# A change to a kernel

A Trainium2 kernel in raw Bass. Each change is traced through the code before it is run; then its result is given, and at the end why.

## The inputs

From the reference program:

~~~python
D_MODEL = 1024
BATCH = 1
SEQ = 256
DEPTH = 2
N_MEM = 256
HEAD_DIM = 64
SWA_HEADS = 8
SWA_KV_HEADS = 2
SWA_GROUP = SWA_HEADS // SWA_KV_HEADS
WINDOW = 128
SB_HEADS = 8
SB_BLOCK = 128
HGRN_HEAD_DIM = 128
HGRN_HEADS = D_MODEL // HGRN_HEAD_DIM
HGRN_CHUNK = 32
XA_HEADS = 4
XA_HEAD_DIM = D_MODEL // XA_HEADS
D_FF = 128 * ((8 * D_MODEL // 3 + 127) // 128)
CONV_WIDTH = 3
ROPE_THETA = 10000.0
EPS = 1e-6
N_EVEN = (DEPTH + 1) // 2
N_ODD = DEPTH // 2
SWA_Q_W = SWA_HEADS * HEAD_DIM
SWA_KV_W = SWA_KV_HEADS * HEAD_DIM
SB_W = SB_HEADS * HEAD_DIM
AB_IN = SWA_Q_W + 2 * SWA_KV_W + 3 * SB_W
AB_OUT = SWA_Q_W + SB_W
N_MIXERS = 2
POOL_WINDOWS = (2, 4, 8, 16)
POOL_GROUPS = len(POOL_WINDOWS)
POOL_GROUP_DIM = D_MODEL // POOL_GROUPS
N_HEADS = 16
N_KV_GROUPS = 4
HEADS_PER_GROUP = N_HEADS // N_KV_GROUPS
HEAD_DIM_2 = D_MODEL // N_HEADS
Q_DIM = N_HEADS * HEAD_DIM_2
KV_DIM = N_KV_GROUPS * HEAD_DIM_2
N_BRANCHES = 3
CMP_STRIDE = 16
CMP_BLOCK = 2 * CMP_STRIDE
def setup_inputs(seed=0):
    out = dict(first_inputs(seed))
    for name, value in second_inputs(seed + 1).items():
        if name != "x":
            out[name + "_2"] = value
    return out
def setup_inputs(seed=0):
    import zlib
    import numpy as np
    out = dict(_drawn_inputs(seed))
    spreads = {}
    factors = {'norm_cross': 8.0,
     'norm_mem': 5.31,
     'swa_q_norm': 5.954,
     'swa_k_norm': 7.579,
     'hgrn_o_norm': 3.441,
     'xa_q_norm': 8.0,
     'xa_k_norm': 7.681,
     'nsa_pe_k_2': 23.017,
     'nsa_pe_v_2': 3.737,
     'swa_sinks': 8.0}
    for name, (base, spread) in spreads.items():
        noise = np.random.default_rng([zlib.crc32(name.encode()), seed]).standard_normal(out[name].shape)
        drawn = base * np.exp(spread * noise) if base else spread * noise
        out[name] = __import__('jax').numpy.asarray(drawn.astype(out[name].dtype))
    for name, factor in factors.items():
        out[name] = (out[name] * factor).astype(out[name].dtype)
    return out
~~~

## The kernel

This version passes the check below. Parts that the changes do not touch are left out, as marked.

~~~python
from contextlib import ExitStack
import concourse.bass as bass
import numpy as np
from concourse import mybir
F32 = mybir.dt.float32
F32R = mybir.dt.float32r
I32 = mybir.dt.int32
U32 = mybir.dt.uint32
ALU = mybir.AluOpType
ACT = mybir.ActivationFunctionType
AX = mybir.AxisListType.X
P = 128
T = 256
D = 1024
NB = D // P
BLK = T
SLOT = 16 * P
QUARTERS = 4
BANKS = 3
RAWS = 6
DEPTH = 4
# ... lines 22 to 61 left out
PHASES, PER_EXPERT, SLOTS = plan()
ARENA = 53184
FIRST = SLOTS - 8 * PER_EXPERT
# ... lines 65 to 84 left out
def build(nc, stream, x_in, mem_in, pos_in, params, consts, stage_consts, w1_in, out):
    ctx = ExitStack()
    with ctx:
# ... lines 88 to 98 left out
        def sem(name):
            return ctx.enter_context(nc.semaphore(name))
# ... lines 101 to 108 left out
        hf = sb("hf", NB * BLK)
        rstd = sb("rstd", BLK)
# ... lines 111 to 128 left out
        ps = ctx.enter_context(nc.psum_tensor("ps", [P, 8, 512], F32))
        assert used[0] <= nc.sbuf_base, (used[0], nc.sbuf_base)
        def C(name, a=0, n=None):
            at, size = CONST[name]
            return const[:, at + a:at + (size if n is None else a + n)]
        def R(name, a=0, n=1):
            return par[:, PARAM[name][0] + a:PARAM[name][0] + a + n]
        def W(block, n=1):
            return work[:, block * BLK:(block + n) * BLK]
        def Wc(col, n):
            return work[:, col:col + n]
        def xb(b, n=1):
            return x[:, b * BLK:(b + n) * BLK]
# ... lines 142 to 149 left out
        banks_drained = sem("banks_drained")
# ... lines 151 to 153 left out
        acc_drained = sem("acc_drained")
        dve_step = sem("dve_step")
# ... lines 156 to 169 left out
        squares_ready = sem("squares_ready")
        squares_folded = sem("squares_folded")
        x_folded = sem("x_folded")
        key_squares_folded = sem("key_squares_folded")
        sums_ready = sem("sums_ready")
        rstd_ready = sem("rstd_ready")
# ... lines 176 to 182 stand in the diff
        pool_added = sem("pool_added")
        pool_first = sem("pool_first")
# ... lines 185 to 302 left out
        def past_last(e, part, s):
            return e == EXPERTS - 1 and part == 1 and s + DEPTH >= PHASES["moe_down1"].n
        slot_weight = lambda e: small[:, 480 + e:481 + e]
        FEW_GATE = 48 * BLK
# ... lines 307 to 313 stand in the diff
        NSA_SLOTS = (4, 5, 0, 1, 2, 3, 6, 8, 7, 9)
# ... lines 315 to 347 left out
        HI_AT = {0: 0, 2: 1, 3: 2, 4: 3, "hg": 4, 6: 5, 7: 6, "pool": 7, "ln0": 8, "ln1": 9}
        SCALED_AT = {2: 0, 3: 1, "hg": 2, 6: 3, 7: 4, "ln": 5}
        HG_RSTD = 448
# ... lines 351 to 457 left out
        def _(pool):
            def split_lo(g, e=0, odd=0):
                pool.wait_ge(hi_ready, e * PER_EXPERT + (g + 1))
                nc.gpsimd.tensor_tensor(wlo[g % RAWS][:, :], raw[g % RAWS][:, :], whi[hi_at(g, odd)][:, :].bitcast(F32),
                                        ALU.subtract).then_inc(lo_ready[g % RAWS], 1)
# ... lines 463 to 475 left out
        def _(act):
            chain = [0]
            def link(ins):
                chain[0] += 1
                ins.then_inc(act_step, 1)
                act.wait_ge(act_step, chain[0])
            def split_hi(g, e=0, odd=0):
                act.wait_ge(raw_loaded[g % RAWS], e * (16 * PER_EXPERT // RAWS) + 16 * (g // RAWS + 1))
                if g >= DEPTH:
                    act.wait_ge(slot_used, e * PER_EXPERT + (g - DEPTH + 1))
                nc.scalar.activation(whi[hi_at(g, odd)][:, :], raw[g % RAWS][:, :], ACT.Copy).then_inc(hi_ready, 1)
            def split_phase(name, then=None):
                ph = PHASES[name]
                for s in range(ph.n):
                    split_hi(ph.g + s + DEPTH)
                    if then is not None and s in then:
                        then[s]()
            def load_log_exp():
                act.preload_act_table_set("natural_log_exp_and_others")
            def norm_act(n, count, eps):
                act.wait_ge(sums_ready, n + 1)
                link(nc.scalar.activation(rstd[:, :], ps[:, 7, 0:BLK], ACT.Ln, scale=1.0 / count, bias=eps_ap(eps)))
                nc.scalar.activation(rstd[:, :], rstd[:, :], ACT.Exp, scale=-0.5).then_inc(rstd_ready, 1)
            def round_quarter(c, src):
                nc.scalar.activation(hh[:, c * 512:(c + 1) * 512], src[:, c * 512:(c + 1) * 512], ACT.Copy).then_inc(hi_done, 1)
            def rms_act(n):
                norm_act(n, D, 1e-6)
                for c in range(QUARTERS):
                    act.wait_ge(norm_scaled, QUARTERS * SCALED_AT[n] + c + 1)
                    round_quarter(c, hf)
            def round_gained(c, at):
                for b in (2 * c, 2 * c + 1):
                    ins = nc.scalar.activation(hh[:, b * BLK:(b + 1) * BLK], xb(b), ACT.Copy, scale=R("norm_mix", at + b))
# ... lines 509 to 520 stand in the diff
                    ins.then_inc(done, 1)
                for c in range(QUARTERS):
                    act.wait_ge(norm_scaled, QUARTERS * (SCALED_AT["ln"] + i) + c + 1)
                    if last:
# ... lines 525 to 536 stand in the diff
                act.wait_ge(negmax_ready, u + 1)
                probs, s0 = PROBS[u % 3], STATS[u % 3]
                if kind == "swa":
                    nc.scalar.activation(small[:, s0 + 12:s0 + 16], small[:, s0 + 8:s0 + 12], ACT.Exp)
                for h in range(4):
                    ins = nc.scalar.activation(probs[:, h * 256:h * 256 + nk], scores[:, h],
                                               ACT.Exp, scale=1.0 if kind == "nsa" else score_scale(kind), bias=small[:, s0 + h:s0 + h + 1],
# ... lines 544 to 563 left out
            def ffn_act(layer, conv, before_last=None):
                for i in range(4):
                    ph = PHASES[f"ffn{layer}_{i}"]
                    if ph.kind == "down":
# ... lines 568 to 573 stand in the diff
                        if conv:
                            gate = Wc(512 * ((ph.g + s) % BANKS), BLK)
                            act.wait_ge(banks_drained, ph.e + s + 1)
                            nc.scalar.activation(gate, gate, ACT.Silu).then_inc(gate_act, 1)
                        else:
                            silu_gate(ph, s)
                        split_hi(ph.g + s + DEPTH)
                    if i == 2:
                        load_log_exp()
# ... lines 583 to 589 left out
            def xa_act(layer, before):
# ... lines 591 to 594 left out
                def mem_squares():
                    act.wait_ge(mem_loaded, 16 * (layer + 1))
                    for c in range(QUARTERS):
                        nc.scalar.activation(hf[:, c * 512:(c + 1) * 512], W(24 + 2 * c, 2), ACT.Square).then_inc(squares_ready, 1)
                mem_squares()
                split_phase(before, {1: lambda: norm_act(layer * 4 + 1, D, 1e-6)})
                def key_squares():
                    act.wait_ge(banks_drained, kv.e + 4)
                    nc.scalar.activation(W(32, 8), W(0, 8), ACT.Square).then_inc(xa_key_squares, 1)
                def head_rstd_of(n, block, bank, banks_read):
# ... lines 605 to 607 left out
                    nc.scalar.activation(r, r, ACT.Exp, scale=-0.5).then_inc(xa_rstd, 1)
# ... lines 609 to 690 left out
            def log_decays():
# ... lines 692 to 694 left out
                for h in range(8):
                    ins = nc.scalar.activation(HG_D[0][:, h * BLK:(h + 1) * BLK], W(8 + h), ACT.Ln,
                                               scale=small[:, 440 + h:441 + h], bias=small[:, 432 + h:433 + h])
# ... lines 698 to 708 left out
            for s in range(hg.n):
                if s in (9, 11):
# ... lines 711 to 714 left out
                    for tt in range(2):
                        nc.scalar.activation(hg_values[:, tt * 1024 + pair * 512:tt * 1024 + (pair + 1) * 512],
                                             ps[:, value_banks("hg_in", pair)[tt], :], ACT.Copy,
                                             scale=small[:, HG_RSTD + tt:HG_RSTD + tt + 1]).then_inc(banks_drained, 1)
# ... lines 719 to 736 left out
            def out_squares(c):
                act.wait_ge(hg_o, c + 1)
                nc.scalar.activation(hf[:, c * 512:(c + 1) * 512], ps[:, c, :], ACT.Square).then_inc(hg_osq, 1)
            def out_log(c):
                act.wait_ge(hg_osum, c + 1)
                nc.scalar.activation(W(8 + 2 * c, 2), ps[:, 4 + c, :], ACT.Ln, scale=1.0 / 128, bias=C("eps6")).then_inc(hg_ln, 1)
            def out_rstd(c):
                act.wait_ge(hg_ln, c + 1)
                nc.scalar.activation(W(8 + 2 * c, 2), W(8 + 2 * c, 2), ACT.Exp, scale=-0.5).then_inc(hg_orstd, 1)
# ... lines 746 to 768 left out
            ffn_act(1, True)
            for g in range(QUARTERS):
                act.wait_ge(acc_drained, QUARTERS + g + 1)
                nc.scalar.activation(pool_sums(1)[:, 2 * g:2 * g + 2, POOL_PAD:POOL_PAD + 1], xb(2 * g, 2).rearrange("p (b t) -> p b t", b=2)[:, :, 0:1],
                                     ACT.Copy).then_inc(pool_first, 1)
            for g in range(QUARTERS):
# ... lines 775 to 786 stand in the diff
            def cmp_hidden_silu():
# ... lines 788 to 793 left out
            def cmp_exponentials():
                act.wait_ge(cmp_shifted, 1)
                rows = CMP_P.rearrange("p (a c) -> p a c", c=32)[:, :, 0:NCMP]
                nc.scalar.activation(rows, rows, ACT.Exp).then_inc(cmp_exp, 1)
            def cmp_probs_kept():
                act.wait_ge(cmp_turned, 1)
# ... lines 800 to 807 stand in the diff
            act.wait_ge(top2_diff, 1)
            nc.scalar.activation(small[:, 504:506], small[:, 504:506], ACT.Exp).then_inc(top2_exp, 1)
# ... lines 810 to 812 left out
            def few_keep_y(e):
                act.wait_ge(slot_used, e * PER_EXPERT + (FIRST + PER_EXPERT))
                at_least(act, spread_out, e * 2)
                nc.scalar.activation(FEW_Y_HI, banks(3), ACT.Identity, scale=slot_weight(e)).then_inc(y_hi, 1)
# ... lines 817 to 848 left out
            with act.Else():
                def expert(e, odd):
                    for part in range(2):
                        gu, down = PHASES[f"moe_gu{part}"], PHASES[f"moe_down{part}"]
                        for s in range(gu.n):
# ... lines 854 to 857 left out
                            split_hi(gu.g + s + DEPTH, e, odd)
                        for s in range(down.n):
# ... lines 860 to 865 stand in the diff
            mm = nc.tensor.matmul
# ... lines 867 to 874 left out
            def keep_warm(bank, n):
                for _ in range(n):
                    mm(ps[:, bank, 0:BLK], zero[:, :], zero[:, :].unsqueeze(1).to_broadcast([P, 2, P]), start=True, stop=True)
            def proj_slot(ph, s, e=0, h=None, odd=0, idle=0, norm=None, first=0, src=None):
# ... lines 879 to 883 left out
                if norm is not None:
                    keep_warm(bank, 6)
                    pe.wait_ge(rstd_ready, norm + 1)
                keep_warm(bank, idle)
                waits = h is not None and s == first
# ... lines 889 to 914 left out
            def proj_pe(name, h, then=None, idle=0, norm=None):
                ph = PHASES[name]
                for s in range(ph.n):
                    if name in VALUES and 0 <= s - VALUES[name] < VALUE_SLOTS[name]:
                        value_slot(name, s)
                    else:
                        proj_slot(ph, s, h=h, idle=0 if s else idle, norm=None if s else norm)
                    if then is not None and s in then:
                        then[s]()
# ... lines 924 to 948 left out
            def acc_zero(start, stop):
                for b in range(4):
# ... lines 951 to 962 stand in the diff
            def two_part_norm_pe(n, k):
                pe.wait_ge(squares_folded, k)
                for b in range(2):
                    mm(ps[:, 7, 0:BLK], C("ones"), hf[:, b * BLK:(b + 1) * BLK], start=(b == 0), stop=False)
                pe.wait_ge(squares_ready, QUARTERS * (n + 1))
# ... lines 968 to 988 stand in the diff
                    ph = PHASES[f"ffn{layer}_{i}"]
                    if ph.kind == "gu":
                        for s in range(ph.n):
                            first = i == 0 and s == 0
                            proj_slot(ph, s, h=h if i == 0 else None, idle=idle if first else 0, norm=norm if first else None)
                        a0 = ph.a
                    else:
                        if i == 1:
                            acc_zero(True, False)
                        for s in range(ph.n):
                            if i == 3 and s == ph.n - 1:
                                down_last(ph, s, a0)
                            else:
                                down_slot(ph, s, a0)
            def turn(dst, src):
                return nc.tensor.transpose(dst, src, ident)
            def softmax_pe(kind, u0, o0, q_at, k_at, v_at, cmp=None, between=None):
                us = units(kind)
                branches = 2 if kind == "nsa" else 1
                for step in range(len(us) + 4):
                    if step < len(us):
# ... lines 1010 to 1015 left out
                        if kind == "nsa" and step == 1:
                            pe.wait_ge(banks_drained, PHASES["nsa_in"].e + PHASES["nsa_in"].n)
# ... lines 1018 to 1272 left out
            for g in range(4):
                keep_warm(7, 0 if g else 20)
                pe.wait_ge(h_ready, QUARTERS * 12 + g + 1)
                for b in range(2):
                    for c in range(2):
                        w = slice(((g * 2 + b) * 2 + c) * P, ((g * 2 + b) * 2 + c + 1) * P)
                        m = slice((2 * g + c) * BLK, (2 * g + c + 1) * BLK)
# ... lines 1280 to 1288 stand in the diff
                pe.wait_ge(x_ready, QUARTERS * 2)
                for tt in range(2):
# ... lines 1291 to 1294 left out
            def group_copies():
# ... lines 1296 to 1301 left out
            def half_turn(n, p):
                pe.wait_ge(banks_drained, e_nsa + p + 1)
                if n >= 4:
                    pe.wait_ge(nsa_roped, n - 3)
                for b in range(2):
                    last = mm(ps[:, ROPE_BANK[n], b * 256:(b + 1) * 256], C("rot"), W(ROPED[n] + b), start=True, stop=True)
                last.then_inc(rope_rot, 1)
            def hidden_layers():
# ... lines 1310 to 1323 left out
            def compressed_half_turn():
                half_turn(3, 5)
                pe.wait_ge(cmp_kv_copied, 1)
                mm(ps[:, 7, 352:412], C("rot"), small[:, 288:348], start=True, stop=True).then_inc(cmp_rot, 1)
# ... lines 1328 to 1338 left out
            def compressed_turns():
                half_turn(5, 7)
                pe.wait_ge(cmp_probs, 1)
# ... lines 1342 to 1348 stand in the diff
            pe.wait_ge(mask_rounded, 2)
# ... lines 1350 to 1356 left out
            def nsa_compressed(g, h, qt):
                tile, rows = 4 * qt + 2 * (h % 2) + h // 2, slice(32 * g, 32 * g + NCMP)
                return rstd[rows, 0:64], CMP_PT[rows, tile * P:(tile + 1) * P]
            softmax_pe("nsa", NSA_U, NSA_O,
                       lambda g, h, qt: W(2 * g + h // 2)[64 * (h % 2):64 * (h % 2) + 64, qt * P:(qt + 1) * P],
                       nsa_key,
# ... lines 1363 to 1369 stand in the diff
                if b % 2 == 0:
# ... lines 1371 to 1448 left out
            def few_expert(e):
                pe.wait_ge(gathered, e + 1)
                for part in range(2):
# ... lines 1452 to 1466 left out
                    for s in range(down.n):
# ... lines 1468 to 1477 left out
                        if part == 1 and e % 2 and e < EXPERTS - 1 and s in (0, 2):
                            if s == 0:
                                pe.wait_ge(y_added, e * 2 + 1)
# ... lines 1481 to 1489 stand in the diff
                pe.wait_ge(x_tokens_lo, 2)
# ... lines 1491 to 1494 left out
                keep_warm(7, 22)
# ... lines 1496 to 1502 stand in the diff
                for n in range(4):
                    last = mm(ps[:, n, :], C("ones"), Wc(n * 512, 512), start=True, stop=True)
# ... lines 1505 to 1525 left out
                def expert(e, odd):
                    for part in range(2):
# ... lines 1528 to 1530 left out
                        for s in range(down.n):
# ... lines 1532 to 1538 stand in the diff
            V = nc.vector
            def step(ins):
                chain[0] = chain[0] + 1
                ins.then_inc(order[0], 1)
            def sync():
                dve.wait_ge(order[0], chain[0])
            def link(ins):
                step(ins)
                sync()
            def split_lo(g, e=0, odd=0):
                dve.wait_ge(hi_ready, e * PER_EXPERT + (g + 1))
                V.tensor_tensor(wlo[g % RAWS][:, :], raw[g % RAWS][:, :], whi[hi_at(g, odd)][:, :].bitcast(F32),
                                ALU.subtract).then_inc(lo_ready[g % RAWS], 1)
# ... lines 1552 to 1554 left out
            def proj_scaled(name, n, then=None):
                ph = PHASES[name]
                for s in range(ph.n):
                    split_lo(ph.g + s + AHEAD)
                    if s == 0:
                        dve.wait_ge(rstd_ready, n + 1)
# ... lines 1561 to 1571 left out
            def proj_add(name, alpha=1.0, square=None, then=None):
                ph = PHASES[name]
                for s in range(ph.n):
# ... lines 1575 to 1577 left out
                    if square is not None:
                        dve.wait_ge(banks_drained, ph.e + s + 1)
                        squares(x[:, :], s)
                        if s in (1, 2):
                            dve.wait_ge(squares_ready, QUARTERS * square + s + 1)
                            if s == 1:
                                step(fold_into(0, 512))
                            else:
                                sync()
                                fold_into(0, 1024).then_inc(squares_folded, 1)
# ... lines 1588 to 1590 left out
            def xs(s):
                return x[:, s * 512:s * 512 + 512]
            def q4(t, c):
                return t[:, c * 512:(c + 1) * 512]
            def squares(src, c):
                V.tensor_tensor(q4(hf, c), q4(src, c), q4(src, c), ALU.mult).then_inc(squares_ready, 1)
            def fold_into(a, b, width=512):
                return V.tensor_tensor(hf[:, a:a + width], hf[:, a:a + width], hf[:, b:b + width], ALU.add)
            def fold_squares(n):
                dve.wait_ge(squares_ready, QUARTERS * (n + 1))
                step(fold_into(0, 512))
# ... lines 1602 to 1611 stand in the diff
            def staged(*stages):
                done = {}
                for t in range(QUARTERS + len(stages) - 1):
                    for j, stage_of in enumerate(stages):
                        c = t - j
                        if 0 <= c < QUARTERS:
                            if j:
                                dve.wait_ge(order[0], done[j - 1, c])
# ... lines 1620 to 1623 left out
            def to_lo(src):
                return lambda c: V.tensor_tensor(q4(hl, c), q4(src, c), q4(hh, c).bitcast(F32), ALU.subtract).then_inc(h_ready, 1)
# ... lines 1626 to 1629 left out
            def low_gained(n, c, at):
                dve.wait_ge(hi_done, QUARTERS * HI_AT[n] + c + 1)
# ... lines 1632 to 1638 left out
            def rms_norm(n, src, gain, at):
                dve.wait_ge(rstd_ready, n + 1)
                for c in range(QUARTERS + 1):
                    if c < QUARTERS:
                        for b in (2 * c, 2 * c + 1):
                            ins = V.scalar_tensor_tensor(out=hf[:, b * BLK:(b + 1) * BLK], in0=src[:, b * BLK:(b + 1) * BLK],
                                                         scalar=R(gain, at + b), in1=rstd[:, :], op0=ALU.mult, op1=ALU.mult)
                        ins.then_inc(norm_scaled, 1)
# ... lines 1647 to 1675 stand in the diff
                s0 = STATS[u % 3]
                dve.wait_ge(scores_ready, u + 1)
# ... lines 1678 to 1684 left out
                V.tensor_tensor(small[:, s0 + 8:s0 + 12], small[:, s0:s0 + 4], R("sinks", 4 * g, 4), ALU.add).then_inc(negmax_ready, 1)
# ... lines 1686 to 1729 left out
            def evacuate(blocks, col, outputs, width=P):
                b0, n = blocks
                view = lambda t: t[:, :].rearrange("p (b c) -> p b c", b=NB)[:, b0:b0 + n, col:col + width]
                src = outputs[:, 0:n * width].rearrange("p (b c) -> p b c", b=n)
                link(V.tensor_copy(view(hh), src))
                V.tensor_tensor(view(hl), src, view(hh).bitcast(F32), ALU.subtract).then_inc(o_drained, 1)
            def conv_ffn(layer, l, alpha, after=None):
                conv = l is not None
# ... lines 1738 to 1780 left out
                for c in range(QUARTERS):
# ... lines 1782 to 1785 left out
                    if after is not None and c == QUARTERS - 1:
                        after(0)
                    V.scalar_tensor_tensor(out=xs(c), in0=xs(c), scalar=alpha, in1=ps[:, 3 + c, :], op0=ALU.mult,
                                           op1=ALU.add).then_inc(acc_drained, 1)
# ... lines 1790 to 1798 stand in the diff
                dve.wait_ge(acc_drained, QUARTERS * (layer + 1))
            def split_act(s, f):
                at = slice(s * BLK, (s + 1) * BLK)
                link(V.tensor_copy(ahi[:, at], f))
                V.tensor_tensor(alo[:, at], f, ahi[:, at].bitcast(F32), ALU.subtract).then_inc(act_ready, 1)
            def xa(layer, before):
                mem, kv, u0 = W(24, 8), PHASES[f"kv{layer}"], XA_U[layer]
                out = PHASES[before]
                def mem_halves():
                    mem_to_hi = lambda c: step(V.tensor_copy(alo[:, c * 512:(c + 1) * 512], q4(mem, c)))
                    lo_at = lambda c: alo[:, 2048 + c * 512:2560 + c * 512] if c < 3 else ahi[:, 2048:2560]
                    mem_to_lo = lambda c: V.tensor_tensor(lo_at(c), q4(mem, c), alo[:, c * 512:(c + 1) * 512].bitcast(F32),
                                                          ALU.subtract).then_inc(h_ready, 1)
                    sync()
                    staged(mem_to_hi, mem_to_lo)
                def mem_norm():
                    dve.wait_ge(rstd_ready, layer * 4 + 2)
# ... lines 1816 to 1818 left out
                for s in range(out.n):
# ... lines 1820 to 1822 left out
                    drain(out, s, lambda bank, s: V.scalar_tensor_tensor(out=xs(s), in0=xs(s), scalar=1.0, in1=ps[:, bank, :],
# ... lines 1824 to 2123 left out
            def mixed(g):
                V.scalar_tensor_tensor(out=r3(q4(hf, g), 2), in0=own(sums[(g + 1) % 2], g)[:, :, pad:], scalar=1.0 / (2 << g), in1=own(xp, g),
                                       op0=ALU.mult, op1=ALU.subtract).then_inc(pool_mixed, 1)
            def low(g):
                dve.wait_ge(hi_done, QUARTERS * HI_AT["pool"] + g + 1)
                low_quarter(g, hf)
            staged(double(0), double(1), double(2), double(3), shorter, mixed, low)
            for g in range(4):
# ... lines 2132 to 2136 left out
                for c in (2 * g, 2 * g + 1):
                    ins = V.scalar_tensor_tensor(out=xb(c), in0=ps[:, c // 2, (c % 2) * BLK:(c % 2 + 1) * BLK],
                                                 scalar=R("pool_scale", c), in1=xb(c), op0=ALU.mult, op1=ALU.add)
                ins.then_inc(pool_added if g < 3 else banks_drained, 1)
# ... lines 2141 to 2153 stand in the diff
                    lanes = Wc(CMP_COLS[br], 8 * CMP_LANE).rearrange("p (j c) -> p j c", c=CMP_LANE)
                    step(V.tensor_copy(lanes[:, :, 64:66], R(pe_name, 0, 16).rearrange("p (n j) -> p j n", n=2)))
# ... lines 2156 to 2177 left out
            def cmp_rope():
                dve.wait_ge(cmp_rot, 1)
                dve.wait_ge(cmp_kv_copied, 1)
                rope(small[:, 288:348], ps[:, 7, 352:412], 4, C("cend_cos"), C("cend_sin"), small[:, 348:408]).then_inc(cmp_roped, 1)
            def cmp_softmax():
# ... lines 2183 to 2193 left out
                V.tensor_tensor(rows, rows, wide(small[:, 512:544]), ALU.subtract).then_inc(cmp_shifted, 1)
# ... lines 2195 to 2238 left out
            softmax_dve("nsa", NSA_U, NSA_O, lambda g: (2 * g, 2))
            attention_whole(NSA_O + 8)
# ... lines 2241 to 2251 stand in the diff
            for tt in range(2):
                step(V.max(small[:, 464 + 8 * tt:472 + 8 * tt], small[:, 448 + 8 * tt:456 + 8 * tt]))
# ... lines 2254 to 2256 left out
            V.tensor_tensor(small[:, 504:506], small[:, 465:474:8], small[:, 464:473:8], ALU.subtract).then_inc(top2_diff, 1)
# ... lines 2258 to 2266 left out
            def tokens_low(tt):
                cols = slice(tt * 1024, (tt + 1) * 1024)
                dve.wait_ge(x_tokens, tt + 1)
                V.tensor_tensor(FEW_TOK_LO[:, cols], banks(3 + 2 * tt), FEW_TOK_HI[:, cols].bitcast(F32), ALU.subtract).then_inc(x_tokens_lo, 1)
            def expert_weights():
# ... lines 2272 to 2281 left out
                V.tensor_tensor(small[:, 576:592], small[:, 576:592], small[:, 592:608], ALU.add).then_inc(routed, 1)
# ... lines 2283 to 2291 left out
            with dve.If(few_flag(dve)):
# ... lines 2293 to 2374 left out
                for c in range(QUARTERS):
                    dve.wait_ge(spread_out, 2 * EXPERTS - 1 + c // 2)
                    V.tensor_tensor(xs(c), xs(c), ps[:, (5, 6, 3, 4)[c], :], ALU.add).then_inc(acc_drained, 1)
            with dve.Else():
# ... lines 2379 to 2410 left out
                for c in range(QUARTERS):
                    V.scalar_tensor_tensor(out=xs(c), in0=xs(c), scalar=ALPHA, in1=ps[:, 3 + c, :], op0=ALU.mult,
# ... lines 2413 to 2418 stand in the diff
    k, n = m.shape
# ... lines 2420 to 2523 left out
~~~

## The check

Each version is built for the chip and then run in the instruction-level simulator with its race detector on. The run must end, and the outputs must be finite and agree with the reference within bounds. A version can fail by a data race, a semaphore race, a deadlock, NaN or inf, wrong values, a read of memory that it has not written, or a refusal by the build. The simulator fills memory that was never written with NaN and refuses most reads of bytes that still belong to an earlier tile.

## Change 1, to the kernel above

~~~diff
--- before.py
+++ after.py
@@ -176,7 +176,8 @@
         mean_ready = sem("mean_ready")
         norm_scaled = sem("norm_scaled")
         hi_done = sem("hi_done")
-        ln_centred = sem("ln_centred")
+        mean_squared = sem("mean_squared")
+        variance_ready = sem("variance_ready")
         x_ready = sem("x_ready")
         h_ready = sem("h_ready")
         pool_ps = sem("pool_ps")
@@ -307,7 +308,8 @@
         SWA_U, XA_U, NSA_U = 0, (4, 6), 8
         SWA_O, SB_O, XA_O, NSA_O = 0, 4, (8, 10), 12
         PROBS = [Wc(10752, 1024), Wc(11776, 1024), hf[:, 0:1024]]
-        MEAN_BANK = (4, 0, 3, 0)
+        MEAN_BANK = (4, 3, 3, 0)
+        FOLDED_X = (W(34, 2), W(9, 2), W(9, 2), W(0, 2))
         STATS = (0, 32, 576)
         PT = [probs_t[:, 1024 * i:1024 * (i + 1)] for i in range(2)]
         AB_SLOTS = (0, 1, 2, 3, 5, 4, 6, 7, 8)
@@ -509,12 +511,16 @@
                 ins.then_inc(hi_done, 1)
             def x_squares(c):
                 nc.scalar.activation(hf[:, c * 512:(c + 1) * 512], x[:, c * 512:(c + 1) * 512], ACT.Square).then_inc(squares_ready, 1)
-            def layer_norm_act(i):
+            def square_final(i, c, done, count):
+                act.wait_ge(done, count)
+                nc.scalar.activation(hf[:, c * 512:(c + 1) * 512], x[:, c * 512:(c + 1) * 512], ACT.Square).then_inc(squares_ready, 1)
+            def layer_norm_act(i, beside=None):
                 last = i >= 2
-                for c in range(QUARTERS):
-                    act.wait_ge(ln_centred, QUARTERS * i + c + 1)
-                    nc.scalar.activation(hf[:, c * 512:(c + 1) * 512], x[:, c * 512:(c + 1) * 512], ACT.Square).then_inc(squares_ready, 1)
-                norm_act(8 + i, D, 1e-5)
+                act.wait_ge(mean_ready, i + 1)
+                nc.scalar.activation(rstd[:, :], ps[:, MEAN_BANK[i], 0:BLK], ACT.Square, scale=1.0 / D).then_inc(mean_squared, 1)
+                act.wait_ge(variance_ready, i + 1)
+                link(nc.scalar.activation(rstd[:, :], rstd[:, :], ACT.Ln))
+                nc.scalar.activation(rstd[:, :], rstd[:, :], ACT.Exp, scale=-0.5).then_inc(rstd_ready, 1)
                 def with_bias(c, to, done):
                     for b in (2 * c, 2 * c + 1):
                         ins = nc.scalar.activation(to[:, b * BLK:(b + 1) * BLK], xb(b), ACT.Identity, bias=R("ln_b", 8 * i + b))
@@ -525,12 +531,15 @@
                         with_bias(c, x, x_ready)
                     else:
                         with_bias(c, hh, hi_done)
+                if beside is not None:
+                    split_hi(beside)
                 if not last:
                     for c in range(QUARTERS):
                         act.wait_ge(h_ready, QUARTERS * (13 + i) + c + 1)
                         with_bias(c, x, x_ready)
             def eps_ap(eps):
-                return C("eps6") if eps == 1e-6 else C("eps5")
+                assert eps == 1e-6
+                return C("eps6")
             def load_exp():
                 act.preload_act_table_set("exp_and_others")
             def exponentials(kind, u, nk, scores):
@@ -568,6 +577,8 @@
                         for s in range(ph.n):
                             if before_last is not None and i == 3 and s == ph.n - 1:
                                 before_last()
+                                if not conv:
+                                    continue
                             split_hi(ph.g + s + DEPTH)
                         continue
                     for s in range(ph.n):
@@ -775,12 +786,16 @@
                 act.wait_ge(pool_mixed, g + 1)
                 round_quarter(g, hf)
                 nc.scalar.activation(x[:, g * 512:(g + 1) * 512], x[:, g * 512:(g + 1) * 512], ACT.Copy, scale=ALPHA).then_inc(pool_scaled, 1)
-            split_phase("pool")
-            layer_norm_act(0)
+            for c in range(QUARTERS):
+                square_final(0, c, pool_added if c < 3 else banks_drained, c + 1 if c < 3 else PHASES["pool"].e + 1)
+            layer_norm_act(0, beside=PHASES["pool"].g + DEPTH)
             act.dma_start(stage[:, :], stage_consts[STAGE["nsa"]]).then_inc(stage_loaded, 16)
             act.dma_start(Wc(8192, 4480), w1_in).then_inc(w1_loaded, 16)
-            ffn_act(2, False)
-            layer_norm_act(1)
+            def ffn_squares():
+                for c in range(QUARTERS):
+                    square_final(1, c, acc_drained, QUARTERS * 2 + c + 1)
+            ffn_act(2, False, ffn_squares)
+            layer_norm_act(1, beside=PHASES["nsa_in"].g - 1 + DEPTH)
             def branch_gates():
                 act.wait_ge(gates_ps, 1)
                 nc.scalar.activation(small[:, 64:160], ps[:, 7, 0:96], ACT.Sigmoid).then_inc(gates_ready, 1)
@@ -800,8 +815,12 @@
                 nc.scalar.activation(CMP_PT, banks(5), ACT.Copy).then_inc(cmp_ready, 1)
             split_phase("nsa_in", {2: branch_gates, 4: cmp_hidden_silu, 7: cmp_exponentials, 8: cmp_probs_kept})
             softmax_act("nsa", NSA_U)
-            split_phase("nsa_out")
-            layer_norm_act(2)
+            nsa_out = PHASES["nsa_out"]
+            for c in range(QUARTERS):
+                if c < QUARTERS - 1:
+                    split_hi(nsa_out.g + c + DEPTH)
+                square_final(2, c, banks_drained, nsa_out.e + c + 1)
+            layer_norm_act(2, beside=FIRST - 1 + DEPTH)
             for tt in range(2):
                 act.wait_ge(x_turned, tt + 1)
                 nc.scalar.activation(FEW_TOK_HI[:, tt * 1024:(tt + 1) * 1024], banks(3 + 2 * tt), ACT.Copy).then_inc(x_tokens, 1)
@@ -860,6 +879,8 @@
                             split_hi(down.g + s + DEPTH, e, odd)
                 expert_pairs(act, expert)
             load_log_exp()
+            for c in range(QUARTERS):
+                square_final(3, c, acc_drained, QUARTERS * 3 + c + 1)
             layer_norm_act(3)
         @block.tensor
         def _(pe):
@@ -951,12 +972,6 @@
                     last = mm(ps[:, 3 + b, :], zero[:, :], zero[:, :].unsqueeze(1).to_broadcast([P, 4, P]), start=start, stop=stop,
                               skip_group_check=True)
                 return last
-            def sums_pe(src, bank, wait):
-                for b in range(NB):
-                    if b % 2 == 0:
-                        wait(b // 2)
-                    last = mm(ps[:, bank, 0:BLK], C("ones"), src[:, b * BLK:(b + 1) * BLK], start=(b == 0), stop=(b == NB - 1))
-                return last
             def folded_norm_pe(k):
                 pe.wait_ge(squares_folded, k)
                 mm(ps[:, 7, 0:BLK], C("ones"), hf[:, 0:BLK], start=True, stop=True).then_inc(sums_ready, 1)
@@ -968,21 +983,30 @@
                 for b in range(2):
                     last = mm(ps[:, 7, 0:BLK], C("ones"), hf[:, (6 + b) * BLK:(7 + b) * BLK], start=False, stop=(b == 1))
                 last.then_inc(sums_ready, 1)
-            def folded_mean_pe(i, k, rest):
-                pe.wait_ge(x_folded, k)
+            def ones_sum(bank, src, start, stop):
                 for b in range(2):
-                    mm(ps[:, MEAN_BANK[i], 0:BLK], C("ones"), hf[:, b * BLK:(b + 1) * BLK], start=(b == 0), stop=False)
-                for c, ready in rest:
-                    ready()
-                    for b in (2 * c, 2 * c + 1):
-                        last = mm(ps[:, MEAN_BANK[i], 0:BLK], C("ones"), xb(b), start=False, stop=(b == NB - 1))
-                last.then_inc(mean_ready, 1)
-            def norm_pe(n):
-                sums_pe(hf, 7, lambda c: pe.wait_ge(squares_ready, QUARTERS * n + c + 1)).then_inc(sums_ready, 1)
-            def layer_norm_pe(i, mean, idle):
-                mean()
-                keep_warm(7, idle)
-                norm_pe(8 + i)
+                    last = mm(ps[:, bank, 0:BLK], C("ones"), src[:, b * BLK:(b + 1) * BLK], start=start and b == 0, stop=stop and b == 1)
+                return last
+            def moments_pe(i, done, count):
+                pe.wait_ge(x_folded, i + 1)
+                ones_sum(MEAN_BANK[i], FOLDED_X[i], True, False)
+                pe.wait_ge(done, count)
+                ones_sum(MEAN_BANK[i], xb(6, 2), False, True).then_inc(mean_ready, 1)
+                pe.wait_ge(squares_ready, QUARTERS * (9 + i))
+                ones_sum(7, hf[:, 6 * BLK:8 * BLK], True, False)
+                pe.wait_ge(squares_folded, 9 + i)
+                ones_sum(7, hf[:, 0:2 * BLK], False, True).then_inc(sums_ready, 1)
+            def last_moments_pe():
+                for c in range(2):
+                    pe.wait_ge(acc_drained, QUARTERS * 3 + c + 1)
+                    ones_sum(MEAN_BANK[3], xb(2 * c, 2), c == 0, False)
+                for c in range(2):
+                    pe.wait_ge(squares_ready, QUARTERS * 11 + c + 1)
+                    ones_sum(7, hf[:, 512 * c:512 * (c + 1)], c == 0, False)
+                pe.wait_ge(x_folded, 4)
+                ones_sum(MEAN_BANK[3], FOLDED_X[3], False, True).then_inc(mean_ready, 1)
+                pe.wait_ge(squares_folded, 12)
+                ones_sum(7, hf[:, 1024:1536], False, True).then_inc(sums_ready, 1)
             def ffn_pe(layer, h, norm, idle):
                 at_least(pe, acc_drained, QUARTERS * layer)
                 for i in range(4):
@@ -1280,9 +1304,9 @@
                         last = split_mm(ps[:, g, b * BLK:(b + 1) * BLK], hi[:, w], lo[:, w], hh[:, m], hl[:, m],
                                         c == 0, c == 1)
                 last.then_inc(pool_ps if g < 3 else slot_used, 1)
-            layer_norm_pe(0, lambda: folded_mean_pe(0, 1, [(3, lambda: pe.wait_ge(banks_drained, PHASES["pool"].e + 1))]), 12)
-            ffn_pe(2, 14, norm=8, idle=22)
-            layer_norm_pe(1, lambda: folded_mean_pe(1, 2, [(3, lambda: pe.wait_ge(acc_drained, QUARTERS * 3))]), 12)
+            moments_pe(0, banks_drained, PHASES["pool"].e + 1)
+            ffn_pe(2, 14, norm=8, idle=16)
+            moments_pe(1, acc_drained, QUARTERS * 3)
             e_nsa = PHASES["nsa_in"].e
             def branch_gates():
                 pe.wait_ge(w1_loaded, 16)
@@ -1342,7 +1366,7 @@
                 for n in range(8):
                     last = turn(ps[:, 5 + n // 4, (n % 4) * P:(n % 4 + 1) * P], CMP_P[:, n * P:(n + 1) * P])
                 last.then_inc(cmp_turned, 1)
-            proj_pe("nsa_in", 15, idle=22, norm=9, then={1: branch_gates, 2: group_copies, 3: hidden_layers, 4: lambda: half_turn(1, 3),
+            proj_pe("nsa_in", 15, idle=16, norm=9, then={1: branch_gates, 2: group_copies, 3: hidden_layers, 4: lambda: half_turn(1, 3),
                                                          5: compressed, 6: compressed_half_turn, 7: compressed_scores,
                                                          8: compressed_turns})
             pe.wait_ge(nsa_roped, 6)
@@ -1363,7 +1387,7 @@
                        lambda g, h, kt, br: Wc(24 * BLK + 512 * br + kt * 256 + g * 64, 64),
                        cmp=nsa_compressed)
             proj_pe("nsa_out", 16)
-            layer_norm_pe(2, lambda: folded_mean_pe(2, 3, [(3, lambda: pe.wait_ge(banks_drained, PHASES["nsa_out"].e + 4))]), 12)
+            moments_pe(2, banks_drained, PHASES["nsa_out"].e + 4)
             pe.wait_ge(rstd_ready, 11)
             keep_warm(7, 14)
             for b in range(NB):
@@ -1481,9 +1505,6 @@
                             else:
                                 pe.wait_ge(gather_kept, e + 2)
                             few_gather((e + 1) // 2, s // 2, 5)
-            def last_norm_pe():
-                layer_norm_pe(3, lambda: sums_pe(x, MEAN_BANK[3], lambda c: pe.wait_ge(acc_drained, QUARTERS * 3 + c + 1)).then_inc(mean_ready, 1),
-                              12)
             with pe.If(few_flag(pe)):
                 pe.wait_ge(places_built, 1)
                 pe.wait_ge(x_tokens, 2)
@@ -1496,7 +1517,7 @@
                 pe.wait_ge(y_kept, EXPERTS)
                 few_spread(EXPERTS - 1, 0, 5)
                 few_spread(EXPERTS - 1, 1, 3)
-                last_norm_pe()
+                last_moments_pe()
             with pe.Else():
                 pe.wait_ge(x_tokens, 2)
                 pe.wait_ge(cw_diag, 1)
@@ -1532,7 +1553,7 @@
                             down_slot(down, s, gu.a, e, odd)
                 expert_pairs(pe, expert)
                 acc_zero(False, True).then_inc(acc_ready, 1)
-                last_norm_pe()
+                last_moments_pe()
         @block.vector
         def _(dve):
             chain, order = [0], [dve_step]
@@ -1602,10 +1623,10 @@
                 link(fold_into(1024, 1536))
                 link(fold_into(0, 1024))
                 fold_into(0, 256, BLK).then_inc(squares_folded, 1)
-            def fold_x(c):
+            def fold_x(i, c):
                 if c == 1:
-                    return V.tensor_tensor(q4(hf, 0), xs(0), xs(1), ALU.add)
-                return V.tensor_tensor(q4(hf, 0), q4(hf, 0), xs(c), ALU.add)
+                    return V.tensor_tensor(FOLDED_X[i], xs(0), xs(1), ALU.add)
+                return V.tensor_tensor(FOLDED_X[i], FOLDED_X[i], xs(c), ALU.add)
             def all_squares(src):
                 for c in range(QUARTERS):
                     squares(src, c)
@@ -1647,29 +1668,42 @@
                     if c:
                         dve.wait_ge(hi_done, QUARTERS * HI_AT[n] + c)
                         low_quarter(c - 1, hf)
+            def fold_final_squares(i):
+                dve.wait_ge(squares_ready, QUARTERS * (8 + i) + 3)
+                link(fold_into(0, 512))
+                fold_into(0, 1024).then_inc(squares_folded, 1)
             def layer_norm(i, g_at, last=False, beside=None):
-                dve.wait_ge(mean_ready, i + 1)
-                for c in range(QUARTERS):
+                def centre(c):
                     for b in (2 * c, 2 * c + 1):
-                        ins = V.scalar_tensor_tensor(out=xb(b), in0=ps[:, MEAN_BANK[i], 0:BLK], scalar=-1.0 / D, in1=xb(b),
-                                                     op0=ALU.mult, op1=ALU.add)
-                    ins.then_inc(ln_centred, 1)
-                if beside is not None:
-                    split_lo(beside)
+                        step(V.scalar_tensor_tensor(out=xb(b), in0=ps[:, MEAN_BANK[i], 0:BLK], scalar=-1.0 / D, in1=xb(b),
+                                                    op0=ALU.mult, op1=ALU.add))
+                dve.wait_ge(squares_ready, QUARTERS * (9 + i))
+                dve.wait_ge(mean_squared, i + 1)
+                centre(0)
+                centre(1)
+                dve.wait_ge(sums_ready, 9 + i)
+                link(V.scalar_tensor_tensor(out=rstd[:, :], in0=ps[:, 7, 0:BLK], scalar=1.0 / D, in1=rstd[:, :],
+                                            op0=ALU.mult, op1=ALU.subtract))
+                V.tensor_scalar(rstd[:, :], rstd[:, :], 0.0, 1e-5, ALU.max, ALU.add).then_inc(variance_ready, 1)
+                centre(2)
+                centre(3)
+                sync()
                 dve.wait_ge(rstd_ready, 9 + i)
-                for c in range(QUARTERS + 2):
+                for c in range(QUARTERS + 1):
                     if c < QUARTERS:
                         for b in (2 * c, 2 * c + 1):
                             ins = V.scalar_tensor_tensor(out=xb(b), in0=xb(b), scalar=R("ln_g", g_at + b), in1=rstd[:, :],
                                                          op0=ALU.mult, op1=ALU.mult)
                         ins.then_inc(norm_scaled, 1)
-                    if c >= 2 and not last:
-                        dve.wait_ge(hi_done, QUARTERS * HI_AT[f"ln{i}"] + c - 1)
-                        for b in (2 * c - 4, 2 * c - 3):
+                    if c and not last:
+                        dve.wait_ge(hi_done, QUARTERS * HI_AT[f"ln{i}"] + c)
+                        for b in (2 * c - 2, 2 * c - 1):
                             cols = slice(b * BLK, (b + 1) * BLK)
                             ins = V.scalar_tensor_tensor(out=hl[:, cols], in0=xb(b), scalar=R("ln_b", 8 * i + b), in1=hh[:, cols].bitcast(F32),
                                                          op0=ALU.add, op1=ALU.subtract)
                         ins.then_inc(h_ready, 1)
+                if beside is not None:
+                    split_lo(beside)
                 if last:
                     dve.wait_ge(x_ready, QUARTERS * (i + 1))
             def maxima(kind, u, g, scores):
@@ -1790,9 +1824,9 @@
                     if not conv and c in (1, 2):
                         dve.wait_ge(acc_drained, QUARTERS * layer + c + 1)
                         if c == 1:
-                            link(fold_x(1))
+                            link(fold_x(1, 1))
                         else:
-                            fold_x(2).then_inc(x_folded, 1)
+                            fold_x(1, 2).then_inc(x_folded, 1)
                 if after is not None:
                     for c in range(1, QUARTERS):
                         after(c)
@@ -2141,13 +2175,15 @@
                 if g in (1, 2):
                     dve.wait_ge(pool_added, g + 1)
                 if g == 1:
-                    link(fold_x(1))
+                    link(fold_x(0, 1))
                 if g == 2:
-                    fold_x(2).then_inc(x_folded, 1)
+                    fold_x(0, 2).then_inc(x_folded, 1)
             dve.wait_ge(pool_added, 3)
+            fold_final_squares(0)
             dve.wait_ge(banks_drained, PHASES["pool"].e + 1)
             layer_norm(0, 0, beside=PHASES["pool"].g + AHEAD)
             conv_ffn(2, None, ALPHA)
+            fold_final_squares(1)
             layer_norm(1, 8, beside=PHASES["nsa_in"].g - 1 + AHEAD)
             def cmp_bias_columns():
                 for br, pe_name in enumerate(("pe_k", "pe_v")):
@@ -2241,11 +2277,12 @@
             def nsa_fold(c):
                 dve.wait_ge(banks_drained, PHASES["nsa_out"].e + c + 1)
                 if c == 1:
-                    link(fold_x(1))
+                    link(fold_x(2, 1))
                 else:
-                    fold_x(2).then_inc(x_folded, 1)
+                    fold_x(2, 2).then_inc(x_folded, 1)
             dve.wait_ge(x_ready, QUARTERS * 2)
             proj_add("nsa_out", ALPHA, then={1: lambda: nsa_fold(1), 2: lambda: nsa_fold(2)})
+            fold_final_squares(2)
             layer_norm(2, 16, last=True, beside=FIRST + AHEAD)
             dve.wait_ge(logits_ps, 1)
             link(V.tensor_copy(small[:, 448:464], ps[:, 1, 0:16]))
@@ -2413,6 +2450,9 @@
                                            op1=ALU.add).then_inc(acc_drained, 1)
             dve.wait_ge(acc_drained, QUARTERS * 4)
             chain[0], order[0] = 0, last_step
+            V.tensor_tensor(FOLDED_X[3], xs(2), xs(3), ALU.add).then_inc(x_folded, 1)
+            dve.wait_ge(squares_ready, QUARTERS * 12)
+            fold_into(1024, 1536).then_inc(squares_folded, 1)
             layer_norm(3, 24, last=True)
 SINK_ORDER = [0, 2, 1, 3, 4, 6, 5, 7]
 def _block_slots(m):
~~~

### Trace

1. Hunks in order.
- Semaphore `ln_centred` goes; `mean_squared` and `variance_ready` come.
- `MEAN_BANK` becomes (4, 3, 3, 0), and `FOLDED_X` places the partial sum of x in `work` blocks 34, 9, 9 and 0 instead of `hf`.
- ACT: `square_final` squares raw x into `hf`. `layer_norm_act` writes squared mean to `rstd`, then takes Ln and Exp after `variance_ready`. `beside` adds a `split_hi`. `eps_ap` accepts 1e-6 only.
- `ffn_act` skips its last `split_hi` when `before_last` is given without conv. Callers for pool, ffn2, nsa_out and the tail get the squares.
- PE: `sums_pe`, `folded_mean_pe`, `norm_pe` and `layer_norm_pe` go. `ones_sum`, `moments_pe` and `last_moments_pe` come, on the mean bank and bank 7. Idle counts fall to 16.
- DVE: `fold_x(i, c)`, `fold_final_squares`, and a rewritten `layer_norm` with var = E[x²] − mean². The tail folds x quarters 2 and 3 into block 0 and squares quarter 3 into quarter 2.

2. Counts of `squares_ready`. Each norm adds 4, and the final norms are numbers 8 to 11. `square_final` adds 4 in each, as the removed loop did. For i=0, DVE waits 35 then 36, and PE waits 36. For i=3, PE waits 45 and 46, and DVE waits 48. The increments come from ACT in program order, so 35 means quarters 0 to 2 are stored. These agree.

3. `squares_folded` is awaited at 9+i, so eight earlier increments are assumed, one for each of norms 0 to 7. The earlier calls are left out. Within the change it gains one for each i: 9, 10, 11 by `fold_final_squares`, and 12 by `fold_into(1024, 1536)`. `x_folded` is 1, 2, 3 as before and 4 in the tail. `sums_ready` is 9+i, one per call. `mean_ready` is i+1.

4. Does any other caller need a removed helper? The printed calls of `layer_norm_pe` and `sums_pe` are all replaced. Lines left out are stated to be untouched, and the printed norm helpers elsewhere are the folded and two-part forms. Both printed `norm_act` calls that survive here use 1e-6 or pass through `rms_act`, which gives 1e-6.

5. First norm, i=0. `square_final(0, c)` waits `pool_added` c+1, or `banks_drained` for c=3, so x quarter c is stored. It overwrites `hf` quarter c, which held the mixed pool values. Their readers are `round_quarter` and `low`. PE waits `h_ready` 48+g+1 before group g, and the DVE addition follows that matmul, so both reads are over.
DVE writes W(34,2) at g=1 and g=2, with `link` between. PE reads it after `x_folded` 1, then xb(6,2) after `banks_drained`. Who next writes columns 8704 to 9215? `act.dma_start(Wc(8192, 4480), w1_in)` does. ACT has waited `mean_ready` before it, and PE completes matmuls in order, so the DMA follows the reads.

6. Partial folds beside PE. `fold_final_squares` writes `hf[0:512]`, reading quarters 1 and 2; PE's first ones_sum on bank 7 reads columns 1536 to 2047. The second reads 0 to 511 after `squares_folded`. No overlap. In bank 7 the first matmul starts and the last stops: start on b=0 of the first call, stop on b=1 of the second. The mean bank is a different bank and its group closes first for i<3. In the tail, groups in banks 0 and 7 interleave; the Trainium skill's PSUM page confines the clearing by a first matmul to its own bank, so neither loses its sum.

7. Does centring race with readers of raw x? `centre` waits `squares_ready` 4(9+i), so ACT is done, and `mean_squared`, which ACT raises after `mean_ready`, so PE is done. DVE's own folds finished before `x_folded`. `centre(0..3)` use `step`, and `sync()` stands before the scaling reads them. The `rstd` chain is ACT Square, DVE subtract, `link`, DVE max and add, `variance_ready`, ACT Ln, `link`, ACT Exp, `rstd_ready`. Every link waits.

8. A serious question: `rstd_ready` used to mean that centring was over. Now it is raised from `variance_ready`, before `centre(2)` and `centre(3)` read the mean bank. PE passes `pe.wait_ge(rstd_ready, norm + 1)` and runs `keep_warm(bank, idle)`. Would a warm-up matmul hit the bank DVE is reading? The PSUM page makes that a collision error. The projection banks come from BANKS = 3, as `(ph.g + s) % BANKS` shows for the gates, so 0 to 2. The mean banks are 4 and 3 for i=0 and 1; the old 0 for i=1 would have been exposed, and the change moves it. For i=2 the warm-up is on bank 7, whose only DVE read precedes `variance_ready`; mean bank 3 is untouched by it. The real matmuls of the next projection need `h_ready`, which follows all centring. After i=2 the reads of x need the final x, whose `x_ready` follows `norm_scaled`; that wait line is partly left out. After i=3 PE writes nothing printed.

9. Bank 3 at i=1: accumulators are banks 3 to 6. `x_folded` 2 is raised only after DVE waited `acc_drained` 8+c+1 with c=2, so bank 3 is drained before PE writes there.

10. Weight splits. ffn2's last down slot skips split nsa_in.g−1+4, and `beside` supplies exactly that. Can ACT then block the last down slot? PE needs slots already split four ahead, so no. Pool has one slot, and `beside` is pool.g+4. nsa_out splits c=0..2 and then FIRST−1+4, which is c=3. Each index is issued once and in order. DVE now issues its `split_lo(beside)` after all `h_ready`, and ACT's deferred split waits only `norm_scaled`, a loaded raw slot and `slot_used` of a finished slot. No cycle.

11. ACT waits for DVE and back at i=0: ACT needs `norm_scaled`, DVE needs `hi_done` 4·HI_AT+c for quarter c−1, c=1..4. ACT's four `with_bias(c, hh, ...)` depend only on `norm_scaled`, and DVE raises quarter c's before it waits `hi_done` for quarter c−1. For c=4 only the low half remains. It ends.

12. Tail. `square_final(3, 0)` now writes `hf` at `acc_drained` 13. In the few branch, DVE's c=0 waits only `spread_out` 2·EXPERTS−1, so `few_spread(EXPERTS - 1, 1, 3)` may still read its operands. If any lay in `hf` this would race. The definitions of FEW_Y and the spread matrices are left out; the printed lines place none in `hf`. W(0,2) is written after `acc_drained` 16, so all spreads or down matmuls are over. PE adds xb(0..3) directly and blocks of quarters 2 and 3 through the fold: all eight are counted, for x and for squares.

13. Numbers and legality. The variance is E[x²]−mean² in fp32 with a clamp at 0 and 1e-5 added, so Ln sees a positive input. The DVE subtraction takes one PSUM operand and one SBUF operand, which the PSUM page permits. Square, Ln and Exp run under the log-exp set or a load the compiler places.

14. Weighing: no fault is found in the printed lines. The riskiest access is DVE's late read of the mean bank in `centre(2)` and `centre(3)` after PE may be released; `MEAN_BANK = (4, 3, 3, 0)` closes it. What stays open is where the few-branch operands lie and the earlier count of `squares_folded`. The forecast is a pass.

Verdict before the run: it passes the check (chance of passing: 77 in 100).

### Result

The version passed the check. It also gave the right result on a Trainium2 chip.

## Why change 1 passed

A near version failed with a data race:

~~~text
PsumBankConflict: PSUM bank conflict (core 0): DVE READ(ps) and the earlier Activation READ(ps) both use PSUM bank 4, partitions 0-31, and nothing orders them: the earlier instruction is Activation instruction #387 and engine DVE is only synchronized with Activation instructions through #386.
Prior Instruction I-2048 : ACT Activation wait:S[mean_ready]>=1 out=[dt.float32@rstd_71_set:[[256, 128], [1, 256]]] in=[dt.float32@ps_set+2048:[[4096, 128], [1, 256]], 0, 0.0009765625, 0] func=ActivationFunctionType.Square  update:S[mean_squared]++1
[cut]
~~~

From that version to this one:

~~~diff
--- before.py
+++ after.py
@@ -309,5 +309,5 @@
         SWA_O, SB_O, XA_O, NSA_O = 0, 4, (8, 10), 12
         PROBS = [Wc(10752, 1024), Wc(11776, 1024), hf[:, 0:1024]]
-        MEAN_BANK = (4, 0, 3, 0)
+        MEAN_BANK = (4, 3, 3, 0)
         FOLDED_X = (W(34, 2), W(9, 2), W(9, 2), W(0, 2))
         STATS = (0, 32, 576)
@@ -1678,10 +1678,9 @@
                         step(V.scalar_tensor_tensor(out=xb(b), in0=ps[:, MEAN_BANK[i], 0:BLK], scalar=-1.0 / D, in1=xb(b),
                                                     op0=ALU.mult, op1=ALU.add))
-                dve.wait_ge(mean_ready, i + 1)
                 dve.wait_ge(squares_ready, QUARTERS * (9 + i))
+                dve.wait_ge(mean_squared, i + 1)
                 centre(0)
                 centre(1)
                 dve.wait_ge(sums_ready, 9 + i)
-                dve.wait_ge(mean_squared, i + 1)
                 link(V.scalar_tensor_tensor(out=rstd[:, :], in0=ps[:, 7, 0:BLK], scalar=1.0 / D, in1=rstd[:, :],
                                             op0=ALU.mult, op1=ALU.subtract))
~~~

The rule comes from the Trainium skill's PSUM page, and the message enforces it: two engines may not use one bank and quadrant at once, reads against reads included.

The place most likely to break is the mean bank. ACT reads it for `ACT.Square, scale=1.0 / D`, and DVE reads it in `centre`; both need the sum that PE announces with `mean_ready`. The line that keeps them apart is `dve.wait_ge(mean_squared, i + 1)`, which stands before `centre(0)`. ACT attaches `mean_squared` to that Square, so its read is complete before DVE begins.

The near version waited for `mean_ready` and `squares_ready` before `centre(0)`, and for `mean_squared` only after `centre(1)`. Its message names the pair: Activation #387, the Square that waits `S[mean_ready]>=1` and reads `ps_set+2048`, against a DVE read of bank 4. 2048 / 512 = 4, which is `MEAN_BANK[0]`. DVE was ordered only through #386, likely the last `square_final` before it. By the skill page the pair could also collide on a chip (no chip run of it is shown).

The later reads by `centre(2)` and `centre(3)` may overlap PE's warm-up matmuls, but for i = 0 and 1 the mean banks are 4 and 3, outside the projection banks 0 to 2. The near version still had bank 0 for i = 1; that line of the diff closes this second hazard, which the message does not report.

The trace in hindsight. The forecast was right. Step 7 decided it by quoting the wait on `mean_squared`, but used it only to show "PE is done"; it never set ACT's Square against DVE's `centre` as two reads of one bank, which is the failure seen. Step 14 ranked PE against `centre(2)` and `centre(3)` first, a real risk that the bank numbers close. Step 8 leaves out that `keep_warm(bank, 6)` runs before the wait on `rstd_ready`; banks 0 to 2 cover that too.

Step 12 rested on left-out placements and step 3 on left-out earlier counts of `squares_folded`. The pass settles the count; it settles the few-branch placement only if that branch was the one run.

To carry over. When a change lets a second engine read a PSUM bank directly, check that the two readers are ordered with each other: both waiting on the producer's semaphore leaves a read-against-read bank collision.
